# A change to a kernel

A Trainium2 kernel in raw Bass. Each change is traced through the code before it is run; then its result is given, and at the end why.

## The inputs

From the reference program:

~~~python
D_MODEL = 1024
BATCH = 1
SEQ = 512
DEPTH = 2
HEAD_DIM = 64
ROPE_THETA = 10000.0
BLOCK = 128
NORM_EPS = 1e-6
NEG_INF = -1e30
DA_HEADS = D_MODEL // (2 * HEAD_DIM)
DA_QK = DA_HEADS * 2 * HEAD_DIM
DA_V = DA_HEADS * 2 * HEAD_DIM
WINDOW = 128
SW_HEADS = D_MODEL // HEAD_DIM
SW_KV_HEADS = 4
SW_GROUP = SW_HEADS // SW_KV_HEADS
FFN_HIDDEN = ((8 * D_MODEL // 3 + 255) // 256) * 256
N_A = DEPTH // 2
N_B = DEPTH - N_A
GRID_W = 64
CTX_LEN = 256
A_WIDTH = 512
B_WIDTH = 512
A_CONV = 3
B_CONV = 31
AB_IN = 3 * A_WIDTH + 2 * B_WIDTH
AB_OUT = A_WIDTH + B_WIDTH
N_HEADS = 16
N_KV_HEADS = 4
Q_GROUP = N_HEADS // N_KV_HEADS
Q_W = N_HEADS * HEAD_DIM
KV_W = N_KV_HEADS * HEAD_DIM
D_FF = 2816
FFN_CONV = 3
EPS = 1e-6
NEG_INF_2 = -1e30
N_EVEN = (DEPTH + 1) // 2
N_ODD = DEPTH // 2
_drawn_inputs = setup_inputs
def setup_inputs(seed=0):
    out = dict(first_inputs(seed))
    for name, value in second_inputs(seed + 1).items():
        if name != "x":
            out[name + "_2"] = value
    return out
def setup_inputs(seed=0):
    import zlib
    import numpy as np
    out = dict(_drawn_inputs(seed))
    spreads = {}
    factors = {'ffn_norm': 3.273,
     'da_q_norm': 3.487,
     'da_k_norm': 3.353,
     'da_lambda': 3.36,
     'da_subln': 3.102,
     'kv_norm': 8.0,
     'k_norm': 8.0,
     'sw_q_norm': 8.0,
     'sw_sinks': 30.795,
     'ctx_2': 12.54,
     'norm_mix_2': 8.0,
     'norm_ffn_2': 64.0,
     'conv_b_bias_2': 200.0,
     'ln_b_gain_2': 200.0,
     'ln_b_bias_2': 200.0,
     'sinks_2': 8.0,
     'final_norm_2': 24.229,
     'c_ctx_2': 3.214,
     'conv_b_2': 6.582,
     'w_qkv_2': 2.681,
     'w_o_2': 2.706}
    for name, (base, spread) in spreads.items():
        noise = np.random.default_rng([zlib.crc32(name.encode()), seed]).standard_normal(out[name].shape)
        drawn = base * np.exp(spread * noise) if base else spread * noise
        out[name] = __import__('jax').numpy.asarray(drawn.astype(out[name].dtype))
    for name, factor in factors.items():
        out[name] = (out[name] * factor).astype(out[name].dtype)
    return out
~~~

## The kernel

This version passes the check below. Parts that the changes do not touch are left out, as marked.

~~~python
import math
import numpy as np
import concourse.bass as bass
from concourse import mybir
from contextlib import ExitStack
F32 = mybir.dt.float32
F32R = mybir.dt.float32r
BF16 = mybir.dt.bfloat16
I32 = mybir.dt.int32
ALU = mybir.AluOpType
ACT = mybir.ActivationFunctionType
AX = mybir.AxisListType.X
P = 128
D = 1024
KT_D = D // P
# ... lines 16 to 18 left out
HD = 64
EPS = 1e-6
# ... lines 21 to 23 left out
LAMBDA_INIT = 0.8 - 0.6 * math.exp(-0.3 * 0)
# ... lines 25 to 40 left out
def make_plan():
    stages = []
    n = dict(block=0, lin=0, tile=0, gate=0, conv=0, norm=0, hset=0, rms=0, ht=0)
    loads = [0, 0, 0, 0]
    def add(kind, blocks, **kw):
        st = dict(kind=kind, nb=blocks, loads0=list(loads), **{key + "0": v for key, v in n.items()}, **kw)
# ... lines 47 to 52 stand in the diff
        else:
            for s in range(4):
                loads[s] += blocks // 4
            n["lin"] += blocks
        n["tile"] += {"ffn": blocks // 2, "cffn": blocks // 2, "mix_b": blocks}.get(kind, 0)
        n["gate"] += {"ffn": blocks // 2, "cffn": blocks // 2, "mix_a": blocks // 2, "mix_c": blocks // 2}.get(kind, 0)
        n["conv"] += blocks if kind == "cffn" else 0
# ... lines 60 to 73 left out
    def ffn(up_kind, layer, toks, tag, next_toks, gates=None, feed=None):
        t0 = tile = 0
        last_tile, loads = [None] * 4, [0] * 4
        def mod_of(groups, per):
# ... lines 78 to 80 left out
            m = dict(layer=layer, n0=tile, per=per, count=min(per * groups, 48 - tile), before=list(last_tile),
                     loads0=list(loads))
# ... lines 83 to 88 left out
        for part, tiles in enumerate(F_PARTS):
# ... lines 90 to 124 left out
    for st, after in zip(stages, stages[1:]):
# ... lines 126 to 128 left out
    for st, after in zip(ring, ring[1:] + [None]):
        st["after"] = after
    for st, before in zip(ring, [None] + ring[:-1]):
# ... lines 132 to 141 left out
def program(nc, dram, out):
    stages = make_plan()
    stack = ExitStack()
    with stack:
        def sbuf(name, shape, dt=F32, where=stack):
            return where.enter_context(nc.sbuf_tensor(name, shape, dt))
        def sem(name):
            return stack.enter_context(nc.semaphore(name))
        X = sbuf("X", [P, KT_D, ALL])
        w_raw = sbuf("w_raw", [P, 4 * D])
# ... lines 152 to 165 left out
        tok_ms = sbuf("tok_ms", [P, 24])
        tok_r = sbuf("tok_r", [P, 24])
        half = sbuf("half", [P, 24])
        work = sbuf("work", [P, 4 * 832])
        wk = work[:].rearrange("p (a n) -> p a n", a=4)
        trig = sbuf("trig", [P, 2, 4, 32])
        lam_e = sbuf("lam_e", [P, 4])
        neg_lam = sbuf("neg_lam", [P, 1])
# ... lines 174 to 180 stand in the diff
        swa_tab = sbuf("swa_tab", [P, 512])
        neg_sink = sbuf("neg_sink", [P, 2, 16])
        sink_e = sbuf("sink_e", [P, 4])
        sw_sum = sbuf("sw_sum", [P, 4])
        def layout(*items):
            at = ExitStack()
            got = [sbuf(name, shape, dt, at) for name, shape, dt in items]
# ... lines 188 to 201 left out
        _, da_qk, da_v, da_T, o_hi, o_lo, da_osb, da_tab_c, da_tab_s, da_osq, da_aT = layout(
# ... lines 203 to 213 left out
            ("sw_sq", [P, 4, ALL], F32))
        _, second_raw = layout(("second_gap", [P, 16 * D], F32), ("second_raw", [P, 3 * D], F32))
        ang, turns = work[:, 512:640], work[:, 640:768]
# ... lines 217 to 222 stand in the diff
        pb = psum[:].rearrange("p (b n) -> p b n", b=8)
        def ps_lin(s, a=0, b=ALL):
            return psum[:, s * 1024 + a:s * 1024 + b]
        def ps_of(st, s, a=0, b=ALL):
# ... lines 227 to 230 left out
        s_loaded = [sem(f"raw_loaded{s}") for s in range(4)]
        s_hi = sem("w_hi_ready")
        s_lo = sem("w_lo_ready")
# ... lines 234 to 263 left out
        s_modd = sem("mod_summed")
        s_trig = sem("trig_args_ready")
        s_trigd = sem("trig_done")
# ... lines 267 to 274 stand in the diff
                    "krms", "krope", "klo", "rms", "rope", "qlo", "mx", "sinkx", "inv", "vzero", "invw", "osb", "olo", "kpr", "pr", "whi")
# ... lines 276 to 281 stand in the diff
                         if st.get("mod") and st["mod"]["layer"] == 0 and u < st["mod"]["per"]) for u in range(4)]
        MOD_TILES = 48
        def padded(q):
# ... lines 285 to 287 left out
        def vcol(name, i=0):
            o = VEC[name][0]
            return vec[:, o + i:o + i + 1]
# ... lines 291 to 350 left out
        def loads_of(st, b, grp=None):
# ... lines 352 to 356 left out
        def _(sp):
            sp.dma_start(pos_i[:], dram["pos"]).then_inc(s_small, 16)
            sp.dma_start(row[:], dram["row"]).then_inc(s_small, 16)
            sp.dma_start(vec[:, 0:KT_D], dram["vec"][:, 0:KT_D]).then_inc(s_gain, 16)
            for k in range(KT_D):
                sp.dma_start(X[:, k, 0:SEQ], dram["x"][:, k, :]).then_inc(s_xk[k], 16)
                sp.dma_start(w_raw[:, 384 * k:384 * (k + 1)], dram["da_qkv"][0, :, 384 * k:384 * (k + 1)])\
                    .then_inc(s_first[k] if k < 2 else s_xk[k], 16)
            sp.dma_start(vec[:, KT_D:], dram["vec"][:, KT_D:]).then_inc(s_in, 16)
            sp.dma_start(ident[:], dram["ident"]).then_inc(s_in, 16)
            sp.dma_start(masks[:], dram["masks"]).then_inc(s_in, 16)
            sp.dma_start(axial[:], dram["axial"]).then_inc(s_in, 16)
            for c in (slice(0, 3 * D // 2), slice(3 * D // 2, 3 * D)):
                sp.dma_start(second_raw[:, c], dram["da_qkv"][1, :, c]).then_inc(s_loaded[0], 16)
            def load_mod(m, g, slot):
                before = m["before"][slot] if isinstance(g, int) and g == 0 else m["n0"] + m["per"] * (g - 1) + slot
                if before is not None:
                    sp.wait_ge(s_modd, before + (MOD_TILES * m["layer"] + 1))
                sp.dma_start(mod_w[slot], dram["w_mod"][m["per"] * g + (MOD_TILES * m["layer"] + m["n0"] + slot), :, :])\
                  .then_inc(s_modl[slot], 16)
            def load(st, b, bi, wait, ncol_src=None):
                n, raw, _, idx = slot_of(st, b)
                if not (isinstance(wait, int) and wait <= 0):
                    sp.wait_ge(s_lo, wait)
                sp.dma_start(w_raw[:, raw:raw + n], dram[st["w"]][bi, :, :]).then_inc(s_loaded[idx], 16)
            for st in stages:
                if "nb" not in st:
                    continue
# ... lines 385 to 392 stand in the diff
                        same = prev["kind"] in ("kv", "q")
                        load(st, b, b, b0 + b - 1 if same or b >= 2 else b0)
                else:
                    linear = prev is not None and prev["kind"] not in ("heads", "kv", "q")
                    m = st.get("mod")
                    for b in range(4):
                        load(st, b, b, b0 + b - 3 if linear else b0)
                        if m and m["n0"] and b < m["per"]:
                            load_mod(m, 0, b)
                    if m and m["n0"] == 0:
                        sp.wait_ge(s_mm, b0)
                        if m["layer"]:
                            sp.wait_ge(s_modd, MOD_TILES)
                        sp.dma_start(mod_c[:], dram["c"]).then_inc(s_cl, 16)
# ... lines 407 to 419 left out
            for kt in range(KT_D):
                sp.wait_ge(s_ht, 8 * stages[-1]["ht0"] + kt + 1)
                sp.dma_start(out[:, kt, :], X[:, kt, 0:SEQ]).then_inc(s_out, 16)
            sp.wait_ge(s_out, 16 * KT_D)
        @block.gpsimd
        def _(pool):
            pool.wait_ge(s_const, 1)
# ... lines 427 to 433 stand in the diff
                pool.tensor_tensor(ang.rearrange("p (t f) -> p t f", t=4), posf.unsqueeze(2).broadcast_to([P, 4, 32]),
                                   rows("inv_freq").unsqueeze(1).broadcast_to([P, 4, 32]), ALU.mult)
                pool.drain()
                ROUND = 1.5 * 2.0 ** 23
                for period in (2 * math.pi * 4096, 2 * math.pi):
# ... lines 439 to 454 left out
                pool.tensor_scalar(ang, mag, -1.0, math.pi / 2, ALU.mult, ALU.add).then_inc(s_trig, 1)
                pool.drain()
            g_head = g4.rearrange("p (n h f) -> p n h f", n=4, h=2)
# ... lines 458 to 465 stand in the diff
                pool.wait_ge(s_trigd, 1)
            def head_table(t):
                cos = trig[:, 0, t, :].unsqueeze(1).broadcast_to([P, 4, 32])
                sin = trig[:, 1, t, :].unsqueeze(1).broadcast_to([P, 4, 32])
# ... lines 470 to 498 left out
            for st in stages:
                if st["kind"] == "norm":
                    root(0, st["toks"] // P, s_ms, st["rms0"] + 1, s_pw)
                elif st["kind"] == "layernorm":
                    root(0, 6, s_ln["ms"], 1, s_ln["pw"])
                elif st["kind"] == "heads":
                    for n in range(7):
                        if n < 2:
                            head_table(n + 2)
                        root(8 + 4 * (n % 2), 12 + 4 * (n % 2), s_da["rms"], n + 1, s_da["pr"])
                    with pool.Fori(0, 6) as h:
                        for t in range(4):
# ... lines 511 to 520 stand in the diff
                    pool.wait_ge(s_modd, MOD_TILES)
                    rope_tables()
                    pool.wait_ge(s_mm, st["block0"])
                    pool.memset(sw_va, 0.0).then_inc(s_swt["a"]["vzero"], 1)
                elif st["kind"] == "kv" and st["tag"] == "a":
                    for t in range(4):
                        root(8 + 4 * (t % 2), 12 + 4 * (t % 2), s_swt["a"]["krms"], t + 1, s_swt["a"]["kpr"])
                elif st["kind"] == "kv":
                    pool.wait_ge(s_mm, st["block0"])
                    pool.memset(sw_va, 0.0)
                    pool.memset(sw_vb[:], 0.0).then_inc(s_swt["b"]["vzero"], 1)
                elif st["kind"] == "q":
                    S = s_swt[st["tag"]]
                    def widen(m):
# ... lines 535 to 541 stand in the diff
                        if m < 14 and not st["ctx"]:
                            root(q_root(m + 2), q_root(m + 2) + 4, S["rms"], m + 3, S["pr"])
        @block.scalar
        def _(act):
            act.wait_ge(s_const, 1)
            act.activation(ratio[:, 2:3], ones[:, 0:1], ACT.Copy)
# ... lines 548 to 554 left out
            for k in range(KT_D):
                act.wait_ge(s_xk[k], 16 if k < 2 else 32)
                act.activation(hx_hi[:, k, :], X[:, k, 0:SEQ], ACT.Copy, scale=vcol("attn_norm0", k)).then_inc(s_hhi, 1)
                if k < 2:
                    act.wait_ge(s_first[k], 16)
                cols = slice(384 * k, 384 * (k + 1))
                act.activation(w_hi[:, cols], w_raw[:, cols], ACT.Copy).then_inc(s_whi0 if k < KT_D - 1 else s_hi, 1)
                if k >= 3:
                    act.wait_ge(s_acc, k - 1 if k > 3 else 2)
                act.activation(wk[:, SQ_SLOT[k % 3], 0:SEQ], X[:, k, 0:SEQ], ACT.Square).then_inc(s_sq, 1)
# ... lines 565 to 567 left out
            act.wait_ge(s_loaded[0], 32)
            for part in range(3):
                act.activation(w_hi[:, 3 * D + D * part:4 * D + D * part], second_raw[:, D * part:D * part + D], ACT.Copy)\
                   .then_inc(s_whi0 if part < 2 else s_hi, 1)
# ... lines 572 to 578 left out
            def split(st, b, bi, grp=None):
                n, raw, off, idx = slot_of(st, b)
                act.wait_ge(s_loaded[idx], 16 * loads_of(st, b, grp))
# ... lines 582 to 596 left out
            def linear(st, evac):
                nb = st["nb"]
# ... lines 599 to 629 left out
            def evac_resid(st):
                if st["squares"] == ALL:
                    act.wait_ge(s_ctx, 16)
                def f(b, s, i):
# ... lines 634 to 637 left out
                    if st["feed"]:
                        gain = vcol(st["feed"], b) if st["feed"] != "none" else 1.0
                        act.activation(hx_hi[:, b, :], X[:, b, 0:n], ACT.Copy, scale=gain).then_inc(s_hhi, 1)
                    act.activation(wk[:, s % 2, 0:n], X[:, b, 0:n], ACT.Square).then_inc(s_sq, 1)
# ... lines 642 to 657 left out
            def evac_cffn(st):
                toks = st["toks"]
                base = VEC[f"conv_ffn{st['layer']}"][0]
                def f(b, s, i):
# ... lines 662 to 665 left out
                    act.activation(wk[:, s, 0:toks], ps_of(st, s, 0, toks), ACT.Copy,
                                   scale=vec[:, bass.ds(b + col, 1)]).then_inc(s_ctap, 1)
# ... lines 668 to 698 left out
            def layernorm(st):
                for j in range(4):
# ... lines 701 to 703 left out
                    act.activation(wk[:, j % 2, 0:ALL], conv_out[:, j, :], ACT.Square).then_inc(s_ln["sq"], 1)
                    act.drain()
                for j in range(4):
                    act.wait_ge(s_ln["t"], j + 1)
                    act.activation(wk[:, 2 + j % 2, 0:ALL], wk[:, j % 2, 0:ALL], ACT.Silu,
                                   bias=vcol("ln_bias", j)).then_inc(s_ln["s"], 1)
# ... lines 710 to 725 left out
            def heads(st):
                S = s_da
                def evac_proj(n, t, par, first=False):
                    bank = t if first else t % 2
                    root = tok_r[:, t:t + 1]
                    act.wait_ge(S["pj"], n + 1)
                    if first and t == 0:
                        act.wait_ge(s_pw, 1)
# ... lines 734 to 741 stand in the diff
                def turned(n, t, par):
                    act.wait_ge(S["trq"], n + 1)
                    act.activation(da_T[:, par, :].rearrange("p (c n) -> p c n", c=2)[:, :, t * P:(t + 1) * P],
# ... lines 745 to 750 left out
                                   pb[:, 4 + i % 2, 0:(i + 1) * P], ACT.Copy).then_inc(S["ate"], 1)
                def outputs_high(h):
                    act.wait_ge(S["otr"], h + 1)
# ... lines 754 to 764 stand in the diff
                       .then_inc(s_hi if part == 2 else S["whi"], 1)
                def slot(h, par, i, first=False, more=True, new=True):
                    j = 4 * h + i
                    for c in range(2):
                        u = 2 * i + c
                        act.wait_ge(S["mx"], 8 * h + (u + 1))
                        act.activation(work[:, 1024 * (i % 2) + 512 * c:1024 * (i % 2) + 512 * c + (i + 1) * P],
                                       pb[:, 2 + c, 0:(i + 1) * P], ACT.Exp, bias=neg_max[:, u:u + 1],
                                       accum_out=row_sum[:, u:u + 1]).then_inc(S["ex"], 1)
                    if not (first and i == 0):
# ... lines 775 to 784 stand in the diff
                        turned(j + 3, 3, par)
                    elif more:
                        turned(j + 3, i - 1, 1 - par)
                evac_proj(0, 0, 0, first=True)
                evac_proj(1, 1, 0, first=True)
                constants()
                evac_proj(2, 2, 0, first=True)
# ... lines 792 to 817 left out
            def kv(st):
                S = s_swt[st["tag"]]
                nt = 6 if st["ctx"] else 4
                def root(t):
                    return tok_r[:, t:t + 1] if st.get("late") else 1.0
# ... lines 823 to 825 left out
                for n in range(2 * nt):
# ... lines 827 to 832 left out
                    if n < nt:
                        if n >= 2:
                            act.wait_ge(S["krope"], n - 1)
                        act.activation(kv_buf(st, 512 + 256 * (n % 2), 768 + 256 * (n % 2)), pb[:, t, 0:256], ACT.Copy,
                                       scale=root(t))
# ... lines 838 to 840 left out
                    else:
                        at = HD * (2 * t + 1)
                        act.activation(sw_va[:, :, at:at + HD], pb[:, t, 0:P].rearrange("p (g f) -> p g f", g=2), ACT.Copy,
                                       scale=root(t))
                        r = act.activation(sw_vb[:, :, at:at + HD],
                                           pb[:, t, P:2 * P].rearrange("p (g f) -> p g f", g=2), ACT.Copy,
                                           scale=root(t))
# ... lines 848 to 851 left out
            def swa(st):
                S = s_swt[st["tag"]]
                def evac_proj(m):
# ... lines 855 to 857 left out
                    root = 1.0 if st["ctx"] else tok_r[:, m % 4:m % 4 + 1]
# ... lines 859 to 867 left out
                def exps(p, x):
                    hh = HALF_HEADS[p % 2][x]
                    col = 4 * (p // 2 % 4) + hh
                    act.wait_ge(S["mx"], 2 * p + x + 1 if st["ctx"] else p + 1)
                    w0, w1 = span(st, p, x)
                    e = e_slot(st, p, x)
                    root = 1.0 if st["ctx"] else tok_r[:, q_root(p // 2) + hh:q_root(p // 2) + hh + 1]
                    r = act.activation(work[:, e:e + (w1 - w0)], psum[:, w0:w1], ACT.Exp, bias=neg_max[:, col:col + 1],
                                       scale=root, accum_out=row_sum[:, col:col + 1])
# ... lines 877 to 892 left out
                def spread_out(m):
                    act.wait_ge(S["spr"], m + 1)
                    if m:
                        act.wait_ge(S["osb"], m)
                    act.activation(sw_invb[:], pb[:, 5, 256:512], ACT.Copy).then_inc(S["invb"], 1)
                    act.drain()
                def outs(m):
                    g, t = m // 4, m % 4
                    act.wait_ge(S["osb"], m + 1)
# ... lines 902 to 904 left out
                def refill(b, part):
                    n, raw, off, idx = slot_of(st, b)
                    if part == 0:
                        act.wait_ge(s_loaded[idx], 16 * loads_of(st, b))
                        act.wait_ge(s_mm, st["block0"] + b - 1)
                    if st.get("wgain"):
                        for k in range(4 * part, 4 * part + 4):
                            r = act.activation(w_hi[:, off + 256 * k:off + 256 * (k + 1)],
                                               w_raw[:, raw + 256 * k:raw + 256 * (k + 1)], ACT.Copy, scale=vcol(st["wgain"], k))
                    else:
                        r = act.activation(w_hi[:, off + D * part:off + D * (part + 1)],
                                           w_raw[:, raw + D * part:raw + D * (part + 1)], ACT.Copy)
                    r.then_inc(s_hi if part else S["whi"], 1)
                    act.drain()
# ... lines 919 to 924 left out
                for p in range(34):
                    m, half = p // 2, p % 2
# ... lines 927 to 968 left out
        def _(dve):
            def bc(ap, n):
                return ap.unsqueeze(2).broadcast_to([P, ap.shape[1], n])
# ... lines 972 to 977 left out
            dve.memset(ratio[:, 0:1], 0.0).then_inc(s_ev, 4)
            dve.drain()
            dve.memset(ratio[:, 1:2], 0.0).then_inc(s_a, 2)
            dve.drain()
            def means(st):
                nt = st["toks"] // P
                dve.wait_ge(s_ss, st["rms0"] + 1)
                dve.tensor_scalar(tok_ms[:, 0:nt], ps_lin(2, 0, nt), 1.0 / D, EPS, ALU.mult, ALU.add).then_inc(s_ms, 1)
# ... lines 986 to 1000 left out
            dve.tensor_reduce(lam_e[:, 0:2], lam_p.rearrange("p (a n) -> p a n", a=2), AX, ALU.add).then_inc(s_trig, 1)
            dve.drain()
            dve.wait_ge(s_gain, 16)
            for k in range(KT_D):
# ... lines 1005 to 1011 left out
                cols = slice(384 * k, 384 * (k + 1))
# ... lines 1013 to 1019 left out
            for part in range(3):
# ... lines 1021 to 1024 left out
                cols = slice(3 * D + D * part, 4 * D + D * part)
# ... lines 1026 to 1054 left out
            def low_weights(st, off, raw, k):
                cols = slice(off + 256 * k, off + 256 * (k + 1))
                return dve.scalar_tensor_tensor(w_lo[:, cols], w_raw[:, raw + 256 * k:raw + 256 * (k + 1)],
                                                vcol(st["wgain"], k), w_hi[:, cols].bitcast(F32), ALU.mult, ALU.subtract)
            def linear(st, evac):
                nb = st["nb"]
# ... lines 1061 to 1063 left out
                def mod(s, i):
# ... lines 1065 to 1067 left out
                    for c in range(2):
                        r = dve.scalar_tensor_tensor(mod_out[c], mod_w[s].rearrange("p (a n) -> p a n", a=4), 1.0,
                                                     mod_c[:, c, :].rearrange("p (a n) -> p a n", a=4), ALU.mult, ALU.mult,
                                                     accum_out=mods[:, m["layer"], c, bass.ds(m["per"] * i + (m["n0"] + s), 1)])
# ... lines 1072 to 1145 left out
            def low_part(q, src, toks, value, tile=None, hi=a_hi, lo=a_lo):
                dve.wait_ge(s_ahi, value)
# ... lines 1148 to 1305 left out
            def mean_squares(sq, col, n, width, done):
                dve.tensor_reduce(tok_ms[:, col:col + n], sq, AX, ALU.add)
                dve.drain()
                dve.tensor_scalar(tok_ms[:, col:col + n], tok_ms[:, col:col + n], 1.0 / width, EPS, ALU.mult, ALU.add)\
                   .then_inc(done, 1)
                dve.drain()
            def rotate(x, t1, t2, tc, ts, done=None):
# ... lines 1313 to 1318 left out
                if done is not None:
                    r.then_inc(done, 1)
                dve.drain()
            def heads(st):
                S = s_da
                def rope(n, t):
# ... lines 1325 to 1332 stand in the diff
                    dve.wait_ge(S["pr"], n + 1)
                    dve.tensor_tensor(x.rearrange("p (n f) -> p n f", n=4), t1.rearrange("p (n f) -> p n f", n=4),
                                      bc(tok_r[:, 8 + 4 * (t % 2):12 + 4 * (t % 2)], HD), ALU.mult).then_inc(S["rope"], 1)
                    dve.drain()
                def combine(h, par, i):
# ... lines 1338 to 1347 stand in the diff
                    dve.drain()
# ... lines 1349 to 1359 stand in the diff
                    dve.drain()
                def outputs_low(h):
                    dve.wait_ge(S["ohi"], h + 1)
                    dve.scalar_tensor_tensor(o_lo[:, h, :], pb[:, 6, :], sub_gain[:, 0:1], o_hi[:, h, :].bitcast(F32),
                                             ALU.mult, ALU.subtract).then_inc(S["olo"], 1)
                    dve.drain()
                def refill(h, par, part):
                    cols = slice(3 * D * par + D * part, 3 * D * par + D * (part + 1))
                    if part < 2:
                        dve.wait_ge(S["whi"], 2 * h + (part + 1))
                    else:
# ... lines 1371 to 1378 stand in the diff
                    for c in range(2):
                        u = 2 * i + c
                        dve.wait_ge(S["sc"], 8 * h + (u + 1))
                        dve.tensor_reduce(neg_max[:, u:u + 1], pb[:, 2 + c, 0:(i + 1) * P], AX, ALU.max,
                                          negate=True).then_inc(S["mx"], 1)
# ... lines 1384 to 1402 stand in the diff
                dve.wait_ge(s_tabs, 4)
                dve.wait_ge(s_in, 16 * LOADS_IN)
# ... lines 1405 to 1411 stand in the diff
                with dve.Fori(0, 2) as p:
                    for par in (1, 0):
                        for i in range(4):
                            slot(2 * p + (2 - par), par, i)
                for i in range(4):
                    slot(5, 1, i)
                for i in range(4):
                    slot(6, 0, i, new=False)
                    if i in (1, 2):
                        split(st["after"], i - 1, i - 1)
# ... lines 1422 to 1428 stand in the diff
                S = s_swt[st["tag"]]
                nt = 6 if st["ctx"] else 4
                k_tab = kv_tmp[:, 2560:3072]
# ... lines 1432 to 1434 left out
                def k_low(t):
                    dve.wait_ge(S["khi"], t + 1)
                    cols = slice(t * P, (t + 1) * P)
                    dve.tensor_tensor(sw_k[HD:P, :, cols], pb[HD:P, 6 + t % 2, :].rearrange("p (g n) -> p g n", g=4),
                                      sw_k[HD:P, :, cols].bitcast(F32), ALU.subtract).then_inc(S["klo"], 1)
# ... lines 1440 to 1477 left out
            def swa(st):
# ... lines 1479 to 1493 left out
                def doubled(m):
                    if m:
                        dve.wait_ge(S["trq"], m)
                    dve.tensor_tensor(sw_dup[:], twice(t1), twice(t2), ALU.add).then_inc(S["rope"], 1)
# ... lines 1498 to 1503 left out
                def maxima(p):
# ... lines 1505 to 1507 left out
                    if st["ctx"]:
                        for x in range(2):
# ... lines 1510 to 1514 left out
                            dve.tensor_tensor(neg_max[:, c:c + 1], neg_max[:, c:c + 1],
                                              sinks[:, sk + hs[x]:sk + hs[x] + 1], ALU.min).then_inc(S["mx"], 1)
                        dve.drain()
                    else:
# ... lines 1519 to 1524 left out
                        dve.wait_ge(S["pr"], m + 1)
# ... lines 1526 to 1528 left out
                        dve.tensor_tensor(neg_max[:, two], neg_max[:, two], sinks[:, sk + hs[0]:sk + hs[0] + 3:2],
                                          ALU.min).then_inc(S["mx"], 1)
# ... lines 1531 to 1538 left out
                def inverses(m):
                    if m:
                        dve.wait_ge(S["invw"], m)
                    dve.wait_ge(S["ex"], 4 * m + 4 if st["ctx"] else 2 * m + 2)
# ... lines 1543 to 1549 stand in the diff
                    dve.tensor_tensor(sw_osb[:], pb[:, 5, 0:256], sw_invb[:], ALU.mult).then_inc(S["osb"], 1)
                    dve.drain()
                def low_outs(m):
                    g, t = m // 4, m % 4
                    dve.wait_ge(S["ohi"], m + 1)
                    dst = (slice(None), slice(2 * g, 2 * g + 2), slice(t * P, (t + 1) * P))
                    dve.tensor_tensor(o_lo[dst], sw_osb[:].rearrange("p (a n) -> p a n", a=2),
                                      o_hi[dst].bitcast(F32), ALU.subtract).then_inc(S["olo"], 1)
                    dve.drain()
                def refill(b, part):
                    n, raw, off, idx = slot_of(st, b)
                    if part == 0:
                        dve.wait_ge(S["whi"], b - 1)
                    else:
                        dve.wait_ge(s_hi, st["block0"] + b + 1)
                    cols = slice(off + D * part, off + D * (part + 1))
                    if st.get("wgain"):
                        for k in range(4 * part, 4 * part + 4):
                            r = low_weights(st, off, raw, k)
                    else:
                        r = dve.tensor_tensor(w_lo[:, cols], w_raw[:, raw + D * part:raw + D * (part + 1)],
                                              w_hi[:, cols].bitcast(F32), ALU.subtract)
                    if part:
                        r.then_inc(s_lo, 1)
                    dve.drain()
# ... lines 1575 to 1579 left out
                for p in range(35):
                    m, half = p // 2, p % 2
# ... lines 1582 to 1620 left out
        def _(pe):
# ... lines 1622 to 1626 left out
            def spread(st_toks, done):
# ... lines 1628 to 1630 left out
                r.then_inc(done, 1)
# ... lines 1632 to 1664 left out
            def start(st, b):
                pe.wait_ge(s_lo, b + (st["block0"] + 1))
                pe.wait_ge(s_ev, b + (st["lin0"] + 1))
            def operand(st, k):
# ... lines 1669 to 1672 left out
                elif st["before"]["kind"] == "heads":
                    pe.wait_ge(s_da["olo"], k + 1)
                elif k == 0:
                    pe.wait_ge(s_swt[st["before"]["tag"]]["olo"], 16)
# ... lines 1677 to 1709 left out
            def heads(st):
                S = s_da
                def project(n, t, par, h):
                    if t == 0:
                        pe.wait_ge(s_lo, h + (st["block0"] + 1))
# ... lines 1715 to 1724 left out
                def turn_qk(n, t):
                    pe.wait_ge(S["rope"], n + 1)
# ... lines 1727 to 1746 left out
                def turn(j, i):
                    pe.wait_ge(S["comb"], j + 1)
# ... lines 1749 to 1761 left out
                def turn_outputs(h):
                    pe.wait_ge(S["osc"], h + 1)
# ... lines 1764 to 1879 left out
            def swa(st):
# ... lines 1881 to 1988 left out
                for p in range(33):
                    m, half = p // 2, p % 2
# ... lines 1991 to 2028 left out
def kernel(**inputs):
# ... lines 2030 to 2034 left out
    def blocks(w, tiles, k0=0, k=KT_D):
# ... lines 2036 to 2040 left out
    dram = {}
# ... lines 2042 to 2057 left out
    inv = 1.0 / (np.float32(10000.0) ** (np.arange(0, HD, 2, dtype=np.float32) / np.float32(HD)))
# ... lines 2059 to 2070 left out
    scale = np.float32(HD ** -0.5)
# ... lines 2072 to 2100 left out
    for name, value in dram.items():
# ... lines 2102 to 2107 left out
~~~

## The check

Each version is built for the chip and then run in the instruction-level simulator with its race detector on. The run must end, and the outputs must be finite and agree with the reference within bounds. A version can fail by a data race, a semaphore race, a deadlock, NaN or inf, wrong values, a read of memory that it has not written, or a refusal by the build. The simulator fills memory that was never written with NaN and refuses most reads of bytes that still belong to an earlier tile. The race detector takes semaphore waits and drains, with what follows from them, as order. Queue order serves between TensorE's matmuls and transposes, except in the row-tile case below; on another engine it does not order a compute instruction's write after an earlier compute instruction's read, whatever the distance. It also counts as data races, when nothing orders them, two engines on one PSUM bank and 32-partition quadrant, reads included; two matmuls from different row tiles of one tiling mode into one bank and quadrant; and two Pool instructions in which different Q7 cores both read or both write the same 16 partitions, the cores being counted from each operand's start partition. A wait on an engine's compute instruction covers its earlier compute instructions. Most reads of SBUF or PSUM bytes last written under another tensor's name are refused, padding included.

## Change 1, to the kernel above

~~~diff
--- before.py
+++ after.py
@@ -47,6 +47,8 @@
         n["block"] += blocks
         if kind == "heads":
             loads[0] += blocks
+            loads[1] += blocks - 2
+            loads[2] += blocks - 2
         elif kind in ("kv", "q"):
             loads[0] += blocks // 2
             loads[2] += blocks // 2
@@ -174,7 +176,8 @@
         sub_gain = sbuf("sub_gain", [P, 1])
         row_sum = sbuf("row_sum", [P, 16])
         neg_max = sbuf("neg_max", [P, 16])
-        inv0 = sbuf("inv0", [P, 8])
+        inv0 = sbuf("inv0", [P, 2, 4, 2])
+        out_eps = sbuf("out_eps", [P, 4])
         ratio = sbuf("ratio", [P, 4])
         sw_vb = sbuf("sw_vb", [P, 2, 13 * HD])
         inv_wide = sbuf("inv_wide", [P, 4, HD])
@@ -217,6 +220,7 @@
         mag, trig_t, posf = work[:, 1344:1472], work[:, 1472:1600], work[:, 1600:1604]
         lam_p = work[:, 2176:2304]
         g4, g4_neg = work[:, 3072:3328], mag
+        head_sq = sw_vb[:, :, 0:4 * (HD + 1)].rearrange("p a (n f) -> p a n f", n=4)
         _, sw_va = layout(("va_gap", [P, 12 * D], F32), ("sw_va", [P, 2, 4 * D], F32))
         sw_va = sw_va[:, :, 3 * D:3 * D + 13 * HD]
         psum = stack.enter_context(nc.psum_tensor("psum", [P, 8 * 512], F32))
@@ -267,8 +271,8 @@
         s_ln = {k: sem(f"ln_{k}") for k in ("conv", "mu", "cent", "sq", "ss", "ms", "pw", "rb", "t", "s")}
         names = ("pj", "trq", "sc", "tra", "av", "otr",
                  "pje", "qte", "ex", "ate", "osq", "ohi",
-                 "rms", "rope", "mx", "comb", "osb", "oms", "osc", "olo",
-                 "pr", "por", "whi")
+                 "rms", "rope", "mx", "comb", "osb", "osc", "olo",
+                 "pr", "por", "whi", "wlo")
         s_da = {k: sem(f"da_{k}") for k in names}
         sw_names = ("kpj", "ktr", "pj", "trq", "sc", "tre", "av", "spr",
                     "kpe", "khi", "pje", "rot", "qhi", "ex", "ete", "invb", "ohi", "sinke",
@@ -276,6 +280,7 @@
         only_a = ("krms", "kpr", "rms", "pr")
         s_swt = {t: {k: sem(f"sw{t}_{k}") for k in sw_names if t == "a" or k not in only_a}
                  for t in ("a", "b")}
+        FIRST_REFILL, REFILL = ((), (0,), (1,), (2,)), ((0, 1), (), (), (2,))
         LOADS_IN = 4
         SQ_SLOT = (0, 1, 3)
         LOADS_MOD = [sum(-(-(st["mod"]["count"] - u) // st["mod"]["per"]) for st in stages
@@ -385,8 +390,18 @@
                 b0, nb = st["block0"], st["nb"]
                 prev = st["before"]
                 if st["kind"] == "heads":
-                    with sp.Fori(2, nb) as i:
-                        load(st, 0, i, i + b0)
+                    def load_part(bi, part):
+                        cols = slice(D * part, D * (part + 1))
+                        sp.dma_start(w_raw[:, cols], dram[st["w"]][bi, :, cols]).then_inc(s_loaded[part], 16)
+                    sp.wait_ge(s_lo, b0 + 2)
+                    for part in range(3):
+                        load_part(2, part)
+                    with sp.Fori(3, nb) as i:
+                        for part in range(2):
+                            sp.wait_ge(s_da["wlo"], 2 * i + (part - 5))
+                            load_part(i, part)
+                        sp.wait_ge(s_lo, i + b0)
+                        load_part(i, 2)
                     sp.dma_start(X[:, :, SEQ:ALL], dram["ctx"]).then_inc(s_ctx, 16)
                 elif st["kind"] in ("kv", "q"):
                     for b in range(nb):
@@ -427,7 +442,14 @@
             def root(a, b, ready, value, done):
                 pool.wait_ge(ready, value)
                 pool.tensor_tensor(tok_r[:, a:b], tok_ms[:, a:b], half[:, a:b], ALU.pow).then_inc(done, 1)
+            def root_of_sum(a, b, ready, value, done):
+                pool.wait_ge(ready, value)
+                pool.tensor_tensor(tok_ms[:, a:b], tok_ms[:, a:b], out_eps[:], ALU.add)
+                pool.drain()
+                pool.tensor_tensor(tok_r[:, a:b], tok_ms[:, a:b], half[:, a:b], ALU.pow).then_inc(done, 1)
             def angles():
+                pool.memset(head_sq[:, :, :, HD:HD + 1], HD * EPS)
+                pool.memset(out_eps[:], P * EPS)
                 pool.wait_ge(s_small, 32)
                 pool.tensor_copy(posf, pos_i[:])
                 pool.drain()
@@ -458,8 +480,8 @@
             g_head_neg = g4_neg.rearrange("p (n f) -> p n f", n=4)
             def head_gains():
                 gains_qk = rows("da_qk_norm")
-                pool.tensor_scalar(g4[:, 0:128], gains_qk[:, 0:128], HD ** -0.5, None, ALU.mult)
-                pool.tensor_copy(g4[:, 128:256], gains_qk[:, 128:256])
+                pool.tensor_scalar(g4[:, 0:128], gains_qk[:, 0:128], 1.0, None, ALU.mult)
+                pool.tensor_scalar(g4[:, 128:256], gains_qk[:, 128:256], HD ** 0.5, None, ALU.mult)
                 pool.drain()
                 pool.tensor_scalar(g_head_neg, g_head[:, :, 1, :], -1.0, None, ALU.mult)
                 pool.drain()
@@ -511,10 +533,10 @@
                             n = t + 7
                             root(8 + 4 * (n % 2), 12 + 4 * (n % 2), s_da["rms"], 4 * h + (n + 1), s_da["pr"])
                             if t == 1:
-                                root(16, 20, s_da["oms"], h + 1, s_da["por"])
+                                root_of_sum(16, 20, s_da["osq"], h + 1, s_da["por"])
                     root(12, 16, s_da["rms"], 32, s_da["pr"])
-                    root(16, 20, s_da["oms"], 7, s_da["por"])
-                    root(16, 20, s_da["oms"], 8, s_da["por"])
+                    root_of_sum(16, 20, s_da["osq"], 7, s_da["por"])
+                    root_of_sum(16, 20, s_da["osq"], 8, s_da["por"])
                     rope_gains()
                     pool.memset(sw_vb[:], 0.0)
                 elif st.get("w") == "fup0_2":
@@ -535,7 +557,7 @@
                         if m:
                             pool.wait_ge(S["spr"], m)
                         pool.wait_ge(S["inv"], m + 1)
-                        pool.tensor_copy(inv_wide[:], inv0[:, 0:4].unsqueeze(2).broadcast_to([P, 4, HD])).then_inc(S["invw"], 1)
+                        pool.tensor_copy(inv_wide[:], inv0[:, 0, 0:2, :].rearrange("p a c -> p (a c)").unsqueeze(2).broadcast_to([P, 4, HD])).then_inc(S["invw"], 1)
                     for m in range(-2, 17):
                         if m >= 1:
                             widen(m - 1)
@@ -734,8 +756,8 @@
                     act.activation(da_qk[:, t, :], pb[:, bank, 0:256], ACT.Copy, scale=root)
                     if not (isinstance(n, int) and n < 2):
                         act.wait_ge(S["rms"], n - 1)
-                    act.activation(work[:, 2048 + 256 * (t % 2):2304 + 256 * (t % 2)], pb[:, bank, 0:256], ACT.Square,
-                                   scale=root)
+                    act.activation(head_sq[:, t % 2, :, 0:HD], pb[:, bank, 0:256].rearrange("p (n f) -> p n f", n=4),
+                                   ACT.Square, scale=root)
                     if t == 0 and not (isinstance(n, int) and n < 8):
                         act.wait_ge(S["av"], n - 4)
                     act.activation(da_v[:, par, t, :], pb[:, bank, 256:384], ACT.Copy, scale=root).then_inc(S["pje"], 1)
@@ -754,11 +776,13 @@
                     act.activation(o_hi[:, h, :], pb[:, 6, :], ACT.Copy, scale=sub_gain[:, 0:1]).then_inc(S["ohi"], 1)
                 def output_squares(h):
                     act.wait_ge(S["osb"], h + 1)
-                    act.activation(da_osq[:], da_osb[:].rearrange("p t e -> p (t e)"), ACT.Square)\
-                       .then_inc(S["osq"], 1)
+                    for t in range(4):
+                        r = act.activation(da_osq[:, t * P:(t + 1) * P], da_osb[:, t, :], ACT.Square,
+                                           accum_out=tok_ms[:, 16 + t:17 + t])
+                    r.then_inc(S["osq"], 1)
                 def refill(h, par, part):
+                    act.wait_ge(s_loaded[part], 16 * (h + (st["loads0"][part] + (1 if part else 3))))
                     if part == 0:
-                        act.wait_ge(s_loaded[0], 16 * (h + (st["loads0"][0] + 3)))
                         act.wait_ge(s_mm, h + (st["block0"] + 1))
                     cols = slice(3 * D * par + D * part, 3 * D * par + D * (part + 1))
                     act.activation(w_hi[:, cols], w_raw[:, D * part:D * (part + 1)], ACT.Copy)\
@@ -775,10 +799,11 @@
                         weights(j - 1, (i - 1) % 4)
                     if i == 1 and not first:
                         output_squares(h - 1)
-                    if i and new:
-                        refill(h, par, i - 1)
                     if i == 3 and not first:
                         outputs_high(h - 1)
+                    if new:
+                        for part in (FIRST_REFILL if first else REFILL)[i]:
+                            refill(h, par, part)
                     if more:
                         evac_proj(j + 4, i, 1 - par)
                     if i == 0:
@@ -1325,8 +1350,8 @@
                     t1, t2 = work[:, 2560:2816], work[:, 2816:3072]
                     x = da_qk[:, t, :]
                     dve.wait_ge(S["pje"], n + 1)
-                    mean_squares(work[:, 2048 + 256 * (t % 2):2304 + 256 * (t % 2)].rearrange("p (n f) -> p n f", n=4),
-                                 8 + 4 * (t % 2), 4, HD, S["rms"])
+                    dve.tensor_reduce(tok_ms[:, 8 + 4 * (t % 2):12 + 4 * (t % 2)],
+                                      head_sq[:, t % 2], AX, ALU.add).then_inc(S["rms"], 1)
                     rotate(x, t1, t2, da_tab_c[:, t], da_tab_s[:, t])
                     dve.tensor_tensor(t1, t1, t2, ALU.add)
                     dve.drain()
@@ -1338,10 +1363,9 @@
                     e0 = work[:, 1024 * (i % 2):1024 * (i % 2) + (i + 1) * P]
                     e1 = work[:, 1024 * (i % 2) + 512:1024 * (i % 2) + 512 + (i + 1) * P]
                     dve.wait_ge(S["ex"], 8 * h + (2 * i + 2))
-                    dve.reciprocal(ratio[:, i:i + 1], row_sum[:, 2 * i + 1:2 * i + 2])
-                    dve.reciprocal(inv0[:, 4 * par + i:4 * par + i + 1], row_sum[:, 2 * i:2 * i + 1])
-                    dve.drain()
-                    dve.scalar_tensor_tensor(ratio[:, i:i + 1], ratio[:, i:i + 1], row_sum[:, 2 * i:2 * i + 1],
+                    dve.reciprocal(inv0[:, par, i, :], row_sum[:, 2 * i:2 * i + 2])
+                    dve.drain()
+                    dve.scalar_tensor_tensor(ratio[:, i:i + 1], inv0[:, par, i, 1:2], row_sum[:, 2 * i:2 * i + 1],
                                              neg_lam[:], ALU.mult, ALU.mult)
                     dve.drain()
                     dve.scalar_tensor_tensor(e0, e1, ratio[:, i:i + 1], e0, ALU.mult, ALU.add).then_inc(S["comb"], 1)
@@ -1349,11 +1373,8 @@
                 def outputs(h, par):
                     dve.wait_ge(S["av"], 4 * h + 4)
                     dve.tensor_tensor(da_osb[:], pb[:, 7, :].rearrange("p (t e) -> p t e", t=4),
-                                      bc(inv0[:, 4 * par:4 * par + 4], P), ALU.mult).then_inc(S["osb"], 1)
-                    dve.drain()
-                def output_means(h):
-                    dve.wait_ge(S["osq"], h + 1)
-                    mean_squares(da_osq[:].rearrange("p (t e) -> p t e", t=4), 16, 4, P, S["oms"])
+                                      bc(inv0[:, par, :, 0], P), ALU.mult).then_inc(S["osb"], 1)
+                    dve.drain()
                 def output_norm(h):
                     dve.wait_ge(S["por"], h + 1)
                     dve.tensor_tensor(da_osb[:], da_osb[:], bc(tok_r[:, 16:20], P), ALU.mult).then_inc(S["osc"], 1)
@@ -1371,8 +1392,7 @@
                         dve.wait_ge(s_hi, h + (st["block0"] + 3))
                     r = dve.tensor_tensor(w_lo[:, cols], w_raw[:, D * part:D * (part + 1)], w_hi[:, cols].bitcast(F32),
                                           ALU.subtract)
-                    if part == 2:
-                        r.then_inc(s_lo, 1)
+                    r.then_inc(s_lo if part == 2 else S["wlo"], 1)
                     dve.drain()
                 def slot(h, par, i, first=False, more=True, new=True):
                     j = 4 * h + i
@@ -1384,19 +1404,18 @@
                     dve.drain()
                     if i == 1 and not first:
                         outputs(h - 1, 1 - par)
-                    if i == 2 and not first:
-                        output_norm(h - 1)
                     if i == 0:
                         rope(j + 3, 3)
                     elif more:
                         rope(j + 3, i - 1)
-                    combine(h, par, i)
-                    if i == 1 and not first:
-                        output_means(h - 1)
-                    if i and new:
-                        refill(h, par, i - 1)
+                    if i == 2 and not first:
+                        output_norm(h - 1)
                     if i == 3 and not first:
                         outputs_low(h - 1)
+                    combine(h, par, i)
+                    if new:
+                        for part in (FIRST_REFILL if first else REFILL)[i]:
+                            refill(h, par, part)
                 for t in range(3):
                     dve.wait_ge(s_tabs, t + 1)
                     rope(t, t)
@@ -1405,7 +1424,7 @@
                 dve.wait_ge(s_trigd, 2)
                 dve.tensor_scalar(neg_lam[:], lam_e[:, 3:4], lam_e[:, 2:3], LAMBDA_INIT, ALU.subtract, ALU.subtract)
                 dve.drain()
-                dve.tensor_scalar(sub_gain[:], vcol("subln"), 1.0 - LAMBDA_INIT, None, ALU.mult)
+                dve.tensor_scalar(sub_gain[:], vcol("subln"), (1.0 - LAMBDA_INIT) * math.sqrt(P), None, ALU.mult)
                 dve.drain()
                 for i in range(4):
                     slot(0, 0, i, first=True)
@@ -1422,7 +1441,6 @@
                 for i in range(4):
                     slot(7, 1, i, more=False, new=False)
                 outputs(7, 1)
-                output_means(7)
                 output_norm(7)
                 outputs_low(7)
             def kv(st):
@@ -1543,7 +1561,7 @@
                     dve.wait_ge(S["sinke"], m + 1)
                     dve.tensor_tensor(sw_sum[:], row_sum[:, 4 * (m % 4):4 * (m % 4) + 4], sink_e[:], ALU.add)
                     dve.drain()
-                    dve.reciprocal(inv0[:, 0:4], sw_sum[:]).then_inc(S["inv"], 1)
+                    dve.reciprocal(inv0[:, 0, 0:2, :].rearrange("p a c -> p (a c)"), sw_sum[:]).then_inc(S["inv"], 1)
                     dve.drain()
                 def outputs(m):
                     dve.wait_ge(S["invb"], m + 1)
~~~

### Trace

1. The hunks, in the diff's order.
 - `make_plan`: heads adds `blocks - 2` to `loads[1]` and `loads[2]`.
 - `inv0` becomes [P,2,4,2]; `out_eps` [P,4] is new; `head_sq` is a view of `sw_vb`.
 - Semaphore `oms` goes and `wlo` comes; `FIRST_REFILL` and `REFILL` are tables.
 - SP loads each weight block in three parts on `s_loaded[0..2]`.
 - Pool: `root_of_sum`, two memsets, new gain factors, `por` fed by `osq`, `widen` reads the reshaped `inv0`.
 - ACT: squares go to `head_sq`; output squares use `accum_out`; refill waits and places change; `outputs_high` precedes refill.
 - DVE: `rope` reduces 65 columns; `combine` uses one reciprocal; `output_means` goes; `output_norm` follows `rope`; `outputs_low` precedes `combine`; `sub_gain` is rescaled.

2. Load counts. The two `second_raw` halves bring `s_loaded[0]` to 32. Blocks 2 to 7 add six part-0 loads, so the total is 8 loads, equal to `blocks`. Parts 1 and 2 get six each, equal to `blocks - 2`. ACT waits `16 * (h + (loads0[part] + (1 if part else 3)))`. With heads as the first loading stage, h=0 gives 48, 16, 16; h=5 gives 128, 96, 96. Those are the last values, and later stages take their base from `loads`.

3. Can a raw part be overwritten too soon? SP waits `wlo` at `2 * i + (part - 5)`: i=3 gives 1 and 2, i=5 gives 5 and 6, i=7 gives 9 and 10. DVE increments `wlo` for parts 0 and 1 of each h, so refill(0) yields 1, 2 and refill(4) yields 9, 10. Block i replaces refill(i-3), which matches. Part 2 waits `s_lo` at `i + b0`; refill(0,2) makes that 3 for i=3. DVE waited for `whi` or `s_hi` first, so ACT's reads are covered too. The same chain orders each new DMA after ACT's wait on the same `s_loaded`, so two loads never fill one count. The first three parts wait `s_lo` at `b0+2`, when block 0's raw columns have been used.

4. Does SP's order block? Its sequence is wlo 1, wlo 2, s_lo 3, wlo 3, wlo 4, s_lo 4. Slot 0 refills parts 0, 1, 2 at i=1, 2, 3; slot 1 refills 0 and 1 at i=0 and 2 at i=3. DVE produces the values in exactly that order.

5. Are weights refilled while PE still reads them? Refill(h) overwrites half `par`, used by head h. ACT evacuates projection 4h+3 in slot (h-1,3), since `evac_proj(j + 4, i, 1 - par)` runs there. At (h,0) part 0 still waits `s_mm` for `h + block0 + 1`; part 1 follows on ACT. DVE's `w_lo` write follows through `whi` at 2h+1 and 2h+2, and part 2 through `s_hi` at h+3. Six refills, h=0 to 5, fill blocks 2 to 7. No early write is left.

6. `head_sq`. The slice is 4*65=260 of 832 columns, viewed [P,2,4,65]. Pool writes column 64 of each group, ACT columns 0 to 63. Who orders Pool's memset before DVE's first read? `dve.wait_ge(s_tabs, t + 1)` precedes `rope(t, t)`. The increment of `s_tabs` lies in left-out lines; `head_table` is a Pool function, whose tables rest on `angles`, and a Pool increment covers the earlier memsets. ACT's rewrite n waits `rms` at n-1, which is now on reduce n-2, the reader of that parity. For n=31 that is 30.

7. `rms` fires earlier than before: is `da_qk` still safe? `da_qk[:, t, :]` for n overwrites what rope(n-4) read. ACT's previous evacuation waited `rms` at n-2, the reduce of n-3, which DVE issues after all of rope(n-4). It is covered.

8. Pool then zeroes `sw_vb`. It has waited `rms` 32 beforehand, so reduce 31 is over, and ACT's last square lies behind `pje` 32. Every write uses the name `sw_vb`.

9. Scaling. The reduce gives sum + 64·EPS, so the root is r/8. The q gain loses 1/8 and the k gain gains 8, so q carries r·g/8 and k carries r·g. For outputs, sum + 128·EPS gives r/√128, and `sub_gain` gains √128. Both match the old values.

10. `tok_ms[:, 16:20]`. Four Squares write one column each and the last increments `osq`, whose wait covers the others. Pool adds `out_eps`, drains, then takes the power. May ACT overwrite a column too soon? `output_squares(h+1)` waits `osb` h+2, which follows `output_norm(h)` on DVE, which waited `por` h+1. `da_osb` is rewritten only after that `por`, hence after ACT read it. `da_osq` has no reader left in the printed lines. `out_eps` is written before the drains in `angles`. All operands are SBUF, so the Trainium skill's rule that GpSimd cannot touch PSUM (PSUM page) is not met.

11. Pool's sequence. Loop trip h=0 serves n=7, 8, then `osq` 1, then 9, 10. ACT makes `osq` 1 in slot (1,1) before `evac_proj` there. DVE issues `outputs(0)` before rope 8, and `output_norm(0)` after rope 9, by when Pool has passed `por` 1. The last trip ends at n=30; then come rms 32, osq 7, osq 8. No circular wait appears here.

12. `inv0`. `reciprocal(inv0[:, par, i, :], row_sum[:, 2 * i:2 * i + 2])` has shapes [P,2] on both sides, after `ex` 8h+2i+2; a drain follows. `ratio` is 1/sum1 · sum0 · neg_lam, as before. `outputs(h-1, 1 - par)` reads the other half. The window stage writes and reads `inv0[:, 0, 0:2, :]` as four adjacent words.

13. Does moving `outputs_low(h-1)` ahead of `combine(h, 3)` close a cycle? It needs `ohi`, from ACT's `outputs_high` in slot 3, after `weights(j - 1)`, which rests on the combine of slot 2. That needs `otr`, from PE's `turn_outputs` after `osc` of slot 2. A cycle would need PE to issue `turn` of this same j first. PE's slot order is left out; ACT's lag of one, `weights(j - 1, (i - 1) % 4)`, points to `turn(j - 1)` there. Nothing printed makes the cycle.

14. Legality and space: the new APs have at most four dims, semaphores stay equal in number, and SBUF grows by 48 bytes before padding. DVE's `tensor_reduce` runs along the free axis, which the Vector page allows.

15. Weighing. The riskiest new access is the split reload of `w_raw`, closed by `sp.wait_ge(s_da["wlo"], 2 * i + (part - 5))`. The one residue is PE's unseen order around `turn_outputs`, a possible hang. The forecast is a pass.

Verdict before the run: it passes the check (chance of passing: 80 in 100).

### Result

The version passed the check. It also gave the right result on a Trainium2 chip.

## Why change 1 passed

A near version failed with a semaphore race:

~~~text
SemaphoreRace: SP (I-78) increments semaphore 101:raw_loaded0 from 32 to 48 and is not ordered after Activation (I-1801)'s wait for it >= 32, which can be met by SP (I-75) (incremented it to 16), SP (I-76) (incremented it to 32) and also by SP (I-76) (incremented it to 32) and this update: on hardware the wait may pass after either.
~~~

From that version to this one:

~~~diff
--- before.py
+++ after.py
@@ -394,5 +394,5 @@
                         cols = slice(D * part, D * (part + 1))
                         sp.dma_start(w_raw[:, cols], dram[st["w"]][bi, :, cols]).then_inc(s_loaded[part], 16)
-                    sp.wait_ge(s_lo, b0 + 1)
+                    sp.wait_ge(s_lo, b0 + 2)
                     for part in range(3):
                         load_part(2, part)
~~~

A place that is easy to break is the first reload. `load_part(2, 0)` raises `s_loaded[0]` from 32 to 48, while ACT waits `act.wait_ge(s_loaded[0], 32)` for the two `second_raw` halves. If SP may issue that reload before ACT's wait has passed and before the halves' increments have landed, its increments can help meet a wait meant for the halves.

`sp.wait_ge(s_lo, b0 + 2)` keeps it right. The second `s_lo` increment belongs to block 1, whose low words need `w_hi` made from `second_raw`, and ACT makes those only after its wait. The DVE lines that link the two are left out, so that link is inferred.

The near version differs only by `b0 + 1`, which shows block 0 done and says nothing of block 1. Its message names this: I-78 goes "from 32 to 48" and is not ordered after I-1801's wait for 32. I-78 is likely `load_part(2, 0)`, and I-75 and I-76 likely the two halves. The earlier kernel had the same order from `load(st, 0, i, i + b0)` at i=2.

The rule comes from the message: an increment that could meet an earlier wait must be ordered after it or after the increments that it counted. The DMA page of the Trainium skill warns likewise of loads in flight sharing one semaphore. The near version on a chip: not run.

The trace in hindsight. The forecast was right. Step 3 holds the deciding line, but reads it by the wrong use.

Step 3: "when block 0's raw columns have been used" gives what `b0 + 1` already shows; `b0 + 2` adds block 1, and so ACT's wait for 32.

Step 3: "two loads never fill one count" holds for the reloads of blocks 3 to 7, which the `wlo` and `s_lo` chain orders after ACT's waits. The step does not show it for the first reload, whose increments only `b0 + 2` keeps out of the count of 32 that the two `second_raw` halves, 16 each, are meant to fill.

Step 15 names the `wlo` wait as the closing line for the reload; the reload that raced in the near version is closed by `s_lo` at `b0 + 2`.

Steps 6 and 13 rest on left-out lines: the `s_tabs` increment and PE's order around `turn_outputs`. The passing run settles the possible hang of step 13.

To carry over. When DMA loads are split or reissued on a semaphore that already serves an earlier wait, check that the first new increment is ordered after that wait or after the increments that it counted, and not only after the reads of the buffer it overwrites.
